# A change to a kernel

A Trainium2 kernel in raw Bass. Each change is traced through the code before it is run; then its result is given, and at the end why.

## The inputs

From the reference program:

~~~python
D_MODEL = 1024
BATCH = 1
SEQ = 128
DEPTH = 2
DEC_BATCH = 1
DEC_SEQ = 512
PAST_LEN = 128
GRID_W = 64
N_EVEN = (DEPTH + 1) // 2
N_ODD = DEPTH // 2
EPS = 1e-6
NEG_INF = -1e30
ROPE_BASE = 10000.0
ATTN_Q_BLOCK = 128
A_HEADS = 4
A_DK = 64
A_DV = 128
A_GATE_RANK = 16
A_GATE_TAU = 16.0
A_CHUNK = 64
B_HEADS = 8
B_Q_RANK = 256
B_KV_RANK = 256
B_NOPE = 64
B_ROPE = 64
B_V = 64
C_GROUPS = 4
C_GROUP_W = 128
C_WINDOWS = (2, 4, 8, 16)
D_HEADS = 8
D_KV_HEADS = 2
D_HEAD = 64
D_WINDOW = 128
D_BLOCK = 128
P_HEADS = 8
P_NKEYS = 128
P_EXPERTS = P_NKEYS * P_NKEYS
P_QDIM = 256
P_TOPK = 16
P_TOKEN_BLOCK = 128
EVEN_SPLIT = (A_HEADS * A_DK, A_HEADS * A_DK, A_HEADS * A_DV, A_HEADS * A_DV, A_GATE_RANK, A_GATE_RANK, B_Q_RANK, B_KV_RANK, B_ROPE)
EVEN_IN = sum(EVEN_SPLIT)
EVEN_MIX = A_HEADS * A_DV + B_HEADS * B_V
ODD_SPLIT = (C_GROUPS * C_GROUP_W, D_HEADS * D_HEAD, D_KV_HEADS * D_HEAD, D_KV_HEADS * D_HEAD)
ODD_IN = sum(ODD_SPLIT)
~~~

The reference program's inputs, by name, type and shape:

~~~text
x_prompt: float32 [1, 128, 1024]
x_sample: float32 [1, 512, 1024]
state_gla: float32 [1, 1, 2, 4, 64, 128]
cache_mla_ckv: float32 [1, 1, 128, 256]
cache_mla_krope: float32 [1, 1, 128, 64]
cache_win_kv: float32 [1, 1, 2, 128, 2, 64]
c: float32 [1, 1024]
c_ctx: float32 [1024]
g_norm: float32 [2, 2, 1024]
w_ada: float32 [2, 1024, 6144]
b_ada: float32 [2, 6144]
w_in_even: float32 [1, 1024, 2144]
w_gate_up: float32 [1, 2, 16, 256]
b_gate_up: float32 [1, 2, 256]
g_gla_out: float32 [1, 128]
g_mla_cq: float32 [1, 256]
g_mla_ckv: float32 [1, 256]
w_mla_uq: float32 [1, 256, 1024]
w_mla_uk: float32 [1, 256, 512]
w_mla_uv: float32 [1, 256, 512]
g_mla_qn: float32 [1, 128]
g_mla_kn: float32 [1, 128]
w_out_even: float32 [1, 1024, 1024]
w_in_odd: float32 [1, 1024, 1280]
w_pool: float32 [1, 4, 128, 128]
pool_scale: float32 [1, 512]
g_win_qn: float32 [1, 64]
g_win_kn: float32 [1, 64]
win_sink: float32 [1, 8]
w_out_odd: float32 [1, 1024, 1024]
peer_wq: float32 [2, 1024, 2048]
peer_subkeys: float32 [2, 8, 2, 128, 128]
peer_u: float32 [2, 16384, 1024]
peer_v: float32 [2, 16384, 1024]
~~~

## The kernel

This version passes the check below. Parts that the changes do not touch are left out, as marked.

~~~python
from contextlib import ExitStack
import numpy as np
import concourse.bass as bass
from concourse import mybir
F32 = mybir.dt.float32
U32 = mybir.dt.uint32
F32R = mybir.dt.float32r
BF16 = mybir.dt.bfloat16
ACT = mybir.ActivationFunctionType
ALU = mybir.AluOpType
AX = mybir.AxisListType
P = 128
D = 1024
KD = D // P
NT = 5
T = NT * P
EPS = 1e-6
LAYERS = 2
NH = 8
# ... lines 20 to 35 left out
ADA_TILES = 6 * D // P
ADA_NOW = 4
LATER = 2 * D // P
# ... lines 39 to 48 left out
MLA_SCALE = 128.0 ** -0.5
# ... lines 50 to 54 left out
C_ID, C_IOTA, C_CUM, C_REST, C_IND, C_SEL, C_ROPE, C_MASK = 0, 128, 256, 512, 768, 770, 1026, 1538
# ... lines 56 to 60 left out
def build_program(nc, a):
    ctx = ExitStack()
    with ctx:
# ... lines 64 to 77 left out
        hT = at_known_place("hT", [P, KD, T])
        gate = at_known_place("gate", [P, 2, 2, D])
        ring = at_known_place("ring", [P, 4, 4096])
# ... lines 81 to 85 left out
        sums = sb("sums", [P, NH])
# ... lines 87 to 98 left out
        ident = const[:, C_ID:C_ID + P]
# ... lines 100 to 120 left out
        idle = hT[:, :, :].rearrange("p k t -> p (k t)")
# ... lines 122 to 124 left out
        attT = attT.rearrange("p (r d q n) -> p r d q n", r=2, d=2, q=2)
        scan_cur = views(NT * EVEN_W + 2048, 512, 512)
        s_out = es.rearrange("p (d n) -> p d n", d=2)
        spare = ring[:, 2:4, :].rearrange("p a b -> p (a b)")
        upd = spare[:, 0:5120].rearrange("p (c d n) -> p c d n", c=10, d=2)
        qdT = spare[:, 5120:7680].rearrange("p (t q n) -> p t q n", t=NT, q=4)
# ... lines 131 to 137 stand in the diff
        kn_sq = [idle[:, 2560 + 512 * t:3072 + 512 * t] for t in range(NT)] + [wgu]
        kn_sq5 = idle[:, 2560:5120]
        latent_junk = arena[:, 15456:15712]
        ctx_ckv, ctx_kr = arena[:, 15968:16224], arena[:, 16224:16288]
        krr = arena[:, 13792:14176].rearrange("p (t n) -> p t n", t=6)
        krt = sq5[:, 0:384].rearrange("p (t n) -> p t n", t=6)
# ... lines 144 to 147 left out
        probs = [pe_[:, 3 + b, 0:1280].rearrange("p (h n) -> p h n", h=2) for b in range(2)]
        pT = pe_[:, 0, 0:1280].rearrange("p (i h n) -> p i h n", i=5, h=2)
# ... lines 150 to 153 left out
        soft_s = spare[:, 0:4096].rearrange("p (b h n) -> p b h n", b=2, h=4)
        probsT = spare[:, 4096:6144].rearrange("p (i h n) -> p i h n", i=4, h=4)
        turned_by = spare[:, 6144:6656].rearrange("p (h n) -> p h n", h=4)
        kT6 = spare[:, 6656:7424]
# ... lines 158 to 177 left out
        h_lo = rounded("h_lo", [P, KD, T], "hT", 0)
# ... lines 179 to 196 left out
        h_flat = hT[:, :, :].rearrange("p k t -> p (k t)")
# ... lines 198 to 200 left out
        row_idx = vecs[:, S_CKV:S_CKV + P].bitcast(U32)
        row_gate, row_act, row_dots, row_scale = (vecs[:, S_CKV + at:S_CKV + at + n]
                                                  for at, n in ((128, P), (256, P), (384, BODY_JOBS), (448, 8)))
        row_scale = row_scale.rearrange("p (b k) -> p b k", b=2)
        names = """
        const_in vecs_in x_in bias_in0 bias_in1 slot_in0 slot_in1
# ... lines 207 to 213 stand in the diff
        kn_ready idx_ready row_in0 row_in1 row_in2 row_in3 row_used dots_copied dots_done scale_ready
        gate_in gate_exp pick_ready pick_full pick_free cols_ready hot_ready g_full g_free stage_out0 stage_out1
        v_in0 v_in1 act_in g_in act_made act_led act_ready v_led v_split v_done o_full acc_zero
        now_in0 now_in1 now_done now_ready
        cond_in cond_ready next_in next_summed next_done next_bias_in next_ready rows_out
        out_state out_cache out_y chain_v chain_a
        """.split()
        sem = {n: ctx.enter_context(nc.semaphore(n)) for n in names}
        total = {}
        class Turn:
# ... lines 224 to 228 left out
            def due(self, name, step=1):
                return sem[name], self.next(name) * step
# ... lines 231 to 233 left out
            def give(self, ins, name):
                ins.then_inc(sem[name], 1)
                total[name] = total.get(name, 0) + 1
                self.eng.wait_ge(sem[name], total[name])
            def link(self, ins):
                self.give(ins, self.chain)
        def bc(ap, n, at):
            ap = ap.unsqueeze(at)
            shape = [int(s) for s in ap.shape]
            shape[at] = n
            return ap.broadcast_to(shape)
# ... lines 245 to 265 left out
        mla_units = [(i, qt, j) for i, qt in enumerate(query_tiles) for j in range(4)]
# ... lines 267 to 279 left out
        def _(pe):
            me = Turn(pe)
            mm = nc.tensor.matmul
            tr = nc.tensor.transpose
# ... lines 284 to 293 left out
            def copied():
                pe.wait_ge(sem["d_free"], me.n["d_full"])
                pe.wait_ge(sem["a_free"], me.n["a_full"])
            last_stream = ["d_full"]
            def open_d():
                n = me.next("d_full") - 1
                me.after("d_free", n - 1)
                last_stream[0] = "d_full"
                return bank[n % 2]
# ... lines 303 to 316 left out
            def ada():
                row_at = {}
                def spread(n):
                    row = ada_rows[0:2, 512 * (n % 2):512 * (n % 2) + 512]
                    pe.wait_ge(sem["d_free"], row_at[n])
# ... lines 322 to 324 left out
                    last.then_inc(sem["d_full"], 1)
                pe.wait_ge(*me.due("silu_done"))
                pe.wait_ge(sem["const_in"], 16)
                for n in range(ADA_NOW):
# ... lines 329 to 331 left out
                    modulation(out, w, bias_rows[0:1, half],
                               (sem[f"bias_in{n % 2}"], 16 * (n // 2 + 1))).then_inc(sem["d_full"], 1)
# ... lines 334 to 338 left out
            def turn_norm(t, s):
                pe.wait_ge(*me.due("xn_ready"))
# ... lines 341 to 345 left out
                if s and t == 1:
                    pe.wait_ge(sem["d_free"], me.n["d_full"] - 1)
                    pe.wait_ge(sem["a_free"], me.n["a_full"] - 1)
# ... lines 349 to 353 left out
            def project(chunks):
                copied()
                for n, (_, w) in enumerate(chunks):
                    weights = slot()[:, 0:KD * w].rearrange("p (k n) -> p k n", k=KD)
                    for t in range(NT):
                        to_d = (n * NT + t) % 2 == 0 and n != 2
# ... lines 360 to 363 left out
                        last.then_inc(sem["d_full" if to_d else "a_full"], 1)
                    slot_done()
                mark(("proj", layer[0]))
            def gla():
                copied()
                pe.wait_ge(sem["wgu_in"], 16)
                for tiles in ((0, 1, 2, 3), (4,)):
# ... lines 371 to 373 left out
                    last.then_inc(sem["d_full"], 1)
                pe.wait_ge(sem["d_free"], me.n["d_full"])
                for t in range(NT):
                    mm(open_d()[:, :], glT[0:33, P * t:P * (t + 1)], wgu[0:33, :],
                       start=True, stop=True).then_inc(sem["d_full"], 1)
                def decays(t):
                    pe.wait_ge(*me.due("la_ready"))
                    for mats in (cum, rest):
# ... lines 382 to 385 left out
                        last.then_inc(sem["a_full"], 1)
# ... lines 387 to 391 left out
                    last.then_inc(sem["a_full"], 1)
                    mark(("exps", t))
                decays(0)
                for t in range(NT):
# ... lines 396 to 399 left out
                    pe.wait_ge(*me.due("exps_mul"))
# ... lines 401 to 431 left out
                    last.then_inc(sem["d_full"], 1)
# ... lines 433 to 449 left out
                def turn_latent(kt):
                    pe.wait_ge(*((sem["ckv_ready"], kt + 1) if kt < NT else (sem["ctx_in"], 32)))
# ... lines 452 to 455 left out
                    last.then_inc(sem["a_full"], 1)
                    turned_at[kt] = me.n["a_full"]
                def keys_and_values(kt):
                    if kt + 1 < 6:
                        turn_latent(kt + 1)
                    pe.wait_ge(sem["a_free"], turned_at[kt])
                    for wk in (w_uk, w_uv):
                        out = open_a()
                        for k in range(2):
                            last = mm(out[:, :], ckvT[kt % 2][:, P * k:P * (k + 1)], wk[:, k, :], start=(k == 0), stop=(k == 1))
                        last.then_inc(sem["a_full"], 1)
                turn_latent(0)
                for kt in range(3):
                    keys_and_values(kt)
                pe.wait_ge(*me.due("s_ready"))
# ... lines 471 to 475 left out
                for t in range(NT):
                    pe.wait_ge(*me.due("oa_ready"))
                    out = open_a()
                    for h in range(4):
                        last = tr(out[:, P * h:P * (h + 1)], pe_[:, t, P * h:P * (h + 1)], ident)
                    last.then_inc(sem["a_full"], 1)
                mark("oa")
            def mla():
                w_uq = ring[:, 1, 0:2048].rearrange("p (k n) -> p k n", k=2)
                latent_at = {}
                def query_step(name, i):
                    if name == "turn_latent":
                        pe.wait_ge(sem["ckv_ready"], NT + i + 1)
                        out = open_a()
                        for k in range(2):
                            at = CQ0 + P * k
                            last = tr(out[:, P * k:P * (k + 1)], pe_[:, query_tiles[i], at:at + P], ident)
                        last.then_inc(sem["a_full"], 1)
                        latent_at[i] = me.n["a_full"]
                    elif name == "products":
                        pe.wait_ge(sem["a_free"], latent_at[i])
                        for half in range(2):
                            out = open_d()
                            for k in range(2):
                                last = mm(out[:, :], ckvT[0][:, P * k:P * (k + 1)], w_uq[:, k, 512 * half:512 * half + 512],
                                          start=(k == 0), stop=(k == 1))
                            last.then_inc(sem["d_full"], 1)
                        if i == NT - 1:
                            slot_done()
                    elif name == "turn":
                        pe.wait_ge(*me.due("q_ready"))
                        turn_heads(qk)
                        mark(("query", i))
                def turn_heads(src):
                    for g in range(2):
                        out = open_a()
                        for h in range(4):
                            last = tr(out[:, P * h:P * (h + 1)], src[:, P * (4 * g + h):P * (4 * g + h + 1)], ident)
                        last.then_inc(sem["a_full"], 1)
                query_step("turn_latent", 0)
                query_step("products", 0)
                for kt in range(6):
                    pe.wait_ge(*me.due("k_ready"))
                    turn_heads(kq[kt % 2])
                    mark(("keys", kt))
                freed[item[0] - 2] = ("a_full", me.n["a_full"])
# ... lines 522 to 526 left out
                def scores(u):
                    i, qt, j = mla_units[u]
                    if j == 0:
                        pe.wait_ge(sem["a_free"], marks[("query", i)]["a_full"])
                    for h in (2 * j, 2 * j + 1):
                        if head[0] >= 2:
                            pe.wait_ge(sem["p_ready"], head[0] - 1)
                        head[0] += 1
                        out = open_heads().rearrange("p a b -> p (a b)")
                        q_lhs = qT[i % 2][:, P * h:P * (h + 1)]
                        for at, n in (((0, P),) if qt == 0 else ((P, 512), (P + 512, P))):
                            to = at - P if qt else 0
                            last = mm(out[:, to:to + n], q_lhs, kT[:, h, at:at + n], start=True, stop=True)
                        last.then_inc(sem["s_full"], 1)
                def open_heads():
                    n = me.next("s_full") - 1
# ... lines 543 to 561 stand in the diff
                    i, qt, j = mla_units[u]
                    pe.wait_ge(sem["d_free"], turned[u]["d_full"])
                    pe.wait_ge(sem["a_free"], turned[u]["a_full"])
                    out = open_a()
                    tiles = key_tiles(qt)
# ... lines 567 to 584 stand in the diff
                band = w[:, 0:3072].rearrange("p (g b n) -> p g b n", g=4, b=6)
                w_pool = w[:, 3072:3584].rearrange("p (g n) -> p g n", g=4)
                for g in range(4):
                    xc = [po_[:, t, XC0 + P * g:XC0 + P * (g + 1)] for t in range(NT)]
                    near = {0: [(0, 0)], 1: [(1, 1), (2, 5)], 2: [(1, 4), (2, 2), (3, 5)],
                            3: [(2, 4), (3, 2), (4, 5)], 4: [(3, 4), (4, 3)]}
                    out = open_d()
                    mm(out[:, 0:P], xc[0], band[:, g, 0, :], start=True, stop=True).then_inc(sem["d_full"], 1)
                    out = open_d()
                    for t in range(1, NT):
                        for i, (u, b) in enumerate(near[t]):
                            last = mm(out[:, P * (t - 1):P * t], xc[u], band[:, g, b, :],
                                      start=(i == 0), stop=(i == len(near[t]) - 1))
                    last.then_inc(sem["d_full"], 1)
                    pe.wait_ge(sem["d_free"], me.n["d_full"])
                    for at, n in ((0, 512), (512, P)):
                        mm(open_a()[:, 0:n], w_pool[:, g, :], yT[:, g % 2, at:at + n],
                           start=True, stop=True).then_inc(sem["a_full"], 1)
                slot_done()
                pe.wait_ge(*me.due("k_ready"))
                pe.wait_ge(sem["kvctx_in"], 32)
                for tiles in ((0, 1, 2, 3), (4, 5)):
                    out = open_a()
                    for i, kt in enumerate(tiles):
                        src = po_[:, kt, KD0:KD0 + P] if kt < NT else kctx
                        last = tr(out[:, P * i:P * (i + 1)], src, ident)
                    last.then_inc(sem["a_full"], 1)
                for qt in range(NT):
                    pe.wait_ge(*me.due("q_ready"))
                    out = open_a()
                    for i in range(4):
                        last = tr(out[:, P * i:P * (i + 1)], po_[:, qt, QD0 + P * i:QD0 + P * (i + 1)], ident)
                    last.then_inc(sem["a_full"], 1)
                copied()
                def scores(u):
# ... lines 620 to 622 left out
                    part = slice(64 * v, 64 * v + 64)
                    local = [t for t in window_tiles(qt) if t < NT]
                    for h in range(4):
                        q_lhs = qT5[part, qt, P * h:P * (h + 1)]
                        n = P * len(local)
                        last = mm(pair[:, h, 0:n], q_lhs, kT6[part, P * local[0]:P * (local[-1] + 1)], start=True, stop=True)
                        if qt:
                            last = mm(pair[:, h, n:n + P], q_lhs, kT6[part, P * 5:P * 6], start=False, stop=True,
                                      skip_group_check=True)
                    last.then_inc(sem["s_full"], 1)
                def turn(u):
                    qt, v = units[u]
                    pe.wait_ge(*me.due("turn_ready"))
                    for i in range(len(window_tiles(qt))):
                        out = open_d()
                        for h in range(4):
                            last = mm(out[:, P * h:P * (h + 1)], soft_s[:, u % 2, h, P * i:P * (i + 1)], turned_by[:, h, :],
                                      start=True, stop=True)
                        last.then_inc(sem["d_full"], 1)
                def product(u):
                    qt, v = units[u]
                    pe.wait_ge(sem["d_free"], me.n["d_full"])
                    out = open_a()
                    tiles = window_tiles(qt)
                    for r in range(2):
                        for i, kt in enumerate(tiles):
                            vals_ = po_[:, kt, VD0 + 64 * v:VD0 + 64 * v + 64] if kt < NT else vctx[:, 64 * v:64 * v + 64]
                            last = mm(out[64 * r:64 * r + 64, 0:256].rearrange("p (h n) -> p h n", h=2), vals_,
                                      probsT[:, i, r::2, :], start=(i == 0), stop=(i == len(tiles) - 1))
                    last.then_inc(sem["a_full"], 1)
# ... lines 653 to 659 left out
            def out_project():
                copied()
                mark(("heads", layer[0]))
                for n in range(2):
                    w = slot().rearrange("p (k n) -> p k n", k=KD)
                    for t in range(NT):
# ... lines 666 to 668 left out
                        last.then_inc(sem["d_full"], 1)
# ... lines 670 to 770 left out
            for l in range(LAYERS):
# ... lines 772 to 774 left out
                if l:
                    pe.wait_ge(sem["x_done"], NT + 3)
# ... lines 777 to 789 left out
        def _(act):
            me = Turn(act, "chain_a")
            do = nc.scalar.activation
            link, give = me.link, me.give
            def take_a():
                n = me.next("a_full")
                act.wait_ge(sem["a_full"], n)
                return bank[2 + (n - 1) % 2]
            def copy_a(dst, w=512, func=ACT.Copy, **how):
                out = take_a()
                src = out[0:int(dst.shape[0]), 0:w]
                if len(dst.shape) == 3:
                    src = src.rearrange("p (k n) -> p k n", k=int(dst.shape[1]))
                give(do(dst, src, func, **how), "a_free")
            def signal(name):
                act.sem_inc(sem[name], 1)
            def root(n, at):
                act.wait_ge(*me.due("var_ready"))
                give(do(stat[:, at:at + n], stat[:, at:at + n], ACT.Sqrt), "std_ready")
            def conditions(l):
                act.wait_ge(sem["cond_in"], 32 * (l + 1))
                for c in range(2):
                    do(cond_row[c], cond_row[c], ACT.Silu).then_inc(sem["cond_ready"], 1)
            def norm_sum(t):
                give(do(junk, x[:, t, :], ACT.Square, accum_out=stat[:, t:t + 1]), "ss_ready")
            def evac_norm(s, t):
                if t == 0:
                    act.wait_ge(*me.due("mods_done"))
# ... lines 818 to 823 left out
                if s:
                    do(R(h_hi[:, 4:8, P * t:P * (t + 1)]), hT[:, 4:8, P * t:P * (t + 1)], ACT.Copy).then_inc(sem["h_led"], 1)
                if s and t == 1:
                    copy_a(h_row[:, 512:1024])
            def split_wq(l, g):
                act.wait_ge(sem[f"wq_in{g % 2}"], 16 * (l * N_SUB // 2 + g // 2 + 1))
                do(R(wq_hi[g % 2][:, :]), wq_raw[g % 2], ACT.Copy).then_inc(sem["wq_led"], 1)
            def second_norm(l):
# ... lines 832 to 837 left out
                for t in range(NT + 2):
                    if t < NT:
                        act.wait_ge(*me.due("x_done"))
# ... lines 841 to 845 left out
            def project(chunks, dst):
                for n, (at, w) in enumerate(chunks):
                    for t in range(NT):
                        if not ((n * NT + t) % 2 == 0 and n != 2):
                            copy_a(dst[:, t, at:at + w], w, ACT.Silu if at == R0 and dst is pe_ else ACT.Copy)
            def gla():
                me.after("d_free", marks[("proj", 0)]["d_full"])
                eps = const[:, C_EPS:C_EPS + 1]
                for n, at in enumerate((CKV0, CQ0)):
                    for t in range(NT):
                        link(do(latent_junk, pe_[:, t, at:at + 256], ACT.Square, accum_out=stat[:, 50 + NT * n + t:51 + NT * n + t]))
                give(do(stat[:, 50:60], stat[:, 50:60], ACT.Sqrt, bias=eps, scale=1.0 / 256), "std_ready")
                for t in range(NT):
                    act.wait_ge(*me.due("z_part"))
                    z = zb[t % 2]
                    link(do(z, z, ACT.Exp, scale=-1.0))
                    give(do(z, z, ACT.Ln, bias=1.0), "z_exp")
                def decays(t):
                    eb, en, es = exps[t % 2]
                    out = take_a()
                    do(eb, out[:, :], ACT.Exp)
                    give(do(en, out[:, :], ACT.Exp, scale=-1.0), "a_free")
                    out = take_a()
                    give(do(es, out[:, :], ACT.Exp), "a_free")
                    out = take_a()
                    give(do(decay[:, t].rearrange("p d q c -> p (d q c)"), out[:, 0:8], ACT.Exp), "a_free")
                decays(0)
                for t in range(NT):
                    if t + 1 < NT:
                        decays(t + 1)
                    copy_a(kiT)
                def turned_latent(kt):
                    if kt < 6:
                        copy_a(ckvT[kt % 2], 256)
                def keys_and_values(kt):
                    turned_latent(kt + 1)
                    out = take_a()
                    do(kn[kt], out[:, :], ACT.Copy)
                    give(do(kn_sq[kt], out[:, :], ACT.Square), "a_free")
                    signal("kn_ready")
                    copy_a(vals[kt])
                turned_latent(0)
                for kt in range(3):
                    keys_and_values(kt)
# ... lines 890 to 893 left out
                for t in range(NT):
                    copy_a(hT[:, 0:4, P * t:P * (t + 1)], scale=vecs[:, S_GO:S_GO + 1])
            def mla():
                def query_step(name, i):
                    if name == "turn_latent":
                        copy_a(ckvT[0], 256)
                    elif name == "products":
                        root(8, 24)
                    elif name == "turn":
                        for g in range(2):
                            copy_a(qT[i % 2][:, 512 * g:512 * g + 512])
                query_step("turn_latent", 0)
                act.wait_ge(*me.due("var_ready"))
                give(do(k_root, k_root, ACT.Sqrt), "std_ready")
                query_step("products", 0)
                for kt in range(6):
                    for g in range(2):
                        copy_a(kT[:, 4 * g:4 * g + 4, P * kt:P * (kt + 1)])
# ... lines 912 to 915 left out
                def soften(u):
                    i, qt, j = mla_units[u]
                    n = P * len(key_tiles(qt))
                    for r in range(2):
                        h = 2 * j + r
                        act.wait_ge(*me.due("m_ready"))
                        at = 2 * ((marks["scores"]["s_full"] + head[0]) % 2)
                        head[0] += 1
                        out = pair[:, at:at + 2, :].rearrange("p a b -> p (a b)")
                        give(do(probs[u % 2][:, r, 0:n], out[:, 0:n], ACT.Exp, bias=stat[:, 32 + h:33 + h],
                                scale=MLA_SCALE, accum_out=sums[:, h:h + 1]), "p_ready")
                soften(0)
                soften(1)
# ... lines 929 to 937 stand in the diff
                act.wait_ge(*me.due("var_ready"))
                do(stat[:, 50:60], stat[:, 50:60], ACT.Sqrt)
                give(do(sums40, sums40, ACT.Sqrt), "std_ready")
                for g in range(4):
                    scale = vecs[:, S_PS + g:S_PS + g + 1]
                    for at, n in ((0, 512), (512, P)):
                        copy_a(hT[:, g, at:at + n], n, scale=scale)
                copy_a(kT6[:, 0:512])
                copy_a(kT6[:, 512:768], 256)
                for qt in range(NT):
                    copy_a(qT5[:, qt, :])
                def soften(u):
                    qt, v = units[u]
                    n = P * len(window_tiles(qt))
                    act.wait_ge(*me.due("m_ready"))
                    for h in range(4):
                        s_ = soft_s[:, u % 2, h, 0:n]
                        do(s_, s_, ACT.Exp, bias=stat[:, 32 + 4 * (u % 2) + h:33 + 4 * (u % 2) + h],
                           accum_out=sums[:, 4 * (u % 2) + h:4 * (u % 2) + h + 1])
                    at = 4 * (u % 2)
                    give(do(sinks[:, at:at + 4], sinks[:, at:at + 4], ACT.Exp), "p_ready")
                soften(0)
                soften(1)
                for u, (qt, v) in enumerate(units):
                    copy_a(hT[:, 4 + 2 * v:6 + 2 * v, P * qt:P * (qt + 1)], 256)
                    if u + 2 < len(units):
                        soften(u + 2)
            def split_u(b, n):
                act.wait_ge(sem[f"u_in{b}"], (n + (3 - b)) * 4)
                do(R(u_hi[b][:, :]), u_raw[b], ACT.Copy).then_inc(sem["u_led"], 1)
            def gelu(b, n):
# ... lines 969 to 971 left out
                do(act_raw[b // 2][:, b % 2, :], unit_act[b], ACT.Gelu).then_inc(sem["gelu_done"], 1)
            def lead_act(b, n):
                for half in range(2):
                    rows = slice(2 * half, 2 * half + 2)
                    act.wait_ge(sem["act_made"], (n - 1) * 2 + (half + 1))
                    do(R(act_hi[b][:, rows, :]), act_in[:, rows, :], ACT.Copy).then_inc(sem["act_led"], 1)
            def lead_v(b, n, raw):
                for half in range(2):
                    cols_ = slice(2 * D * half, 2 * D * (half + 1))
                    act.wait_ge(sem[f"v_in{half}"], n * 16)
                    do(R(v_hi[b][:, cols_]), raw[:, cols_], ACT.Copy).then_inc(sem["v_led"], 1)
# ... lines 983 to 985 left out
            def retrieve(l):
# ... lines 987 to 989 left out
                for g in range(N_SUB):
                    for half, (at, w) in enumerate(HALVES):
                        act.wait_ge(sem["q_full"], 2 * (g0 + g) + half + 1)
                        ins = do(qsT[:, g % 2, at:at + w], query_bank(g, half)[:, 0:w], ACT.Copy)
# ... lines 994 to 1002 left out
                    do(scs[:, g % 2, :, :].rearrange("p t n -> p (t n)"), score_act[:, 0:T], ACT.Copy).then_inc(sem["sc_ready"], 1)
                    split_u((n + 4) % N_U, n0 + n + 4)
                for n in range(LEAD, MATRIX):
# ... lines 1006 to 1008 left out
                    if n == LEAD + 5:
                        act.wait_ge(*me.due("gate_in"))
                        give(do(fin_v, fin_v, ACT.Exp), "gate_exp")
                with act.Fori(0, TURNS) as i:
                    for k in range(BODY):
# ... lines 1014 to 1016 left out
                        for m in range(job_at[k], job_at[k + 1]):
# ... lines 1018 to 1021 left out
                            do(stage[:, f % 2, :, at:at + 4], onehot_act[m % 4].rearrange("p (q j) -> p j q", q=4),
                               ACT.Copy).then_inc(sem["g_free"], 1)
                for n in range(TAIL, NEXP):
# ... lines 1025 to 1027 left out
                    if n == TAIL:
                        act.wait_ge(sem["dots_copied"], TURNS * (l + 1))
                        do(row_act, row_act, ACT.Gelu).then_inc(sem["dots_done"], 1)
# ... lines 1031 to 1052 left out
            for l in range(LAYERS):
                if l == 0:
                    act.wait_ge(sem["x_in"], 16)
                for t in range(NT):
                    if l:
                        act.wait_ge(*me.due("x_done"))
# ... lines 1059 to 1074 left out
        def _(sp):
# ... lines 1076 to 1091 left out
            for l in range(LAYERS):
                first = 0 if l == 0 else per_layer[0]
                if l:
                    sp.wait_ge(sem["x_done"], 2 * NT)
# ... lines 1096 to 1201 left out
            sp.wait_ge(sem["x_done"], 4 * NT)
# ... lines 1203 to 1206 left out
        def _(pool):
# ... lines 1208 to 1246 left out
            pool.wait_ge(sem["ckv_ready"], 1)
            pool.dma_start(a["ckv"], pe_[:, 0, CKV0:CKV0 + 256]).then_inc(sem["out_cache"], 16)
            pool.dma_start(a["kr"], pe_[:, 0, KR0:KR0 + 64]).then_inc(sem["out_cache"], 16)
            for l in range(LAYERS):
                if l == 1:
                    pool.wait_ge(sem["x_done"], 2 * NT)
# ... lines 1253 to 1256 left out
                    pool.wait_ge(sem["k_ready"], 7)
                    pool.dma_start(a["win"][0], po_[:, 0, KD0:KD0 + P]).then_inc(sem["out_cache"], 16)
                    pool.dma_start(a["win"][1], po_[:, 0, VD0:VD0 + P]).then_inc(sem["out_cache"], 16)
                pool.wait_ge(sem["x_done"], NT * (2 * l + 1))
# ... lines 1261 to 1284 left out
        def _(dve):
# ... lines 1286 to 1289 left out
            def take_d():
                n = me.next("d_full")
                dve.wait_ge(sem["d_full"], n)
                return bank[(n - 1) % 2]
# ... lines 1294 to 1305 left out
            def inverse_root(ss):
                dve.wait_ge(*me.due("std_ready"))
# ... lines 1308 to 1315 left out
                    give(V.tensor_copy(ada_rows[0:2, 512 * (n % 2):512 * (n % 2) + 512], out[0:2, :]), "d_free")
# ... lines 1317 to 1337 left out
            def later_mods():
                dve.wait_ge(sem["next_bias_in"], 16)
                own = next_col[:, LATER:ADA_TILES, :]
# ... lines 1341 to 1344 left out
            def prepare(t):
                dve.wait_ge(*me.due("ss_ready"))
                rstd(stat[:, t:t + 1], D)
                give(ts(xn[t], x[:, t, :], stat[:, t:t + 1], None, ALU.mult), "xn_ready")
            def split_h(t):
                here = slice(P * t, P * (t + 1))
                tt(R(h_lo[:, :, here]), hT[:, :, here], h_hi[:, :, here], ALU.subtract).then_inc(sem["h_split"], 1)
            def evac_norm(s, t):
# ... lines 1353 to 1358 left out
                if s:
                    here = slice(P * t, P * (t + 1))
                    link(V.tensor_copy(R(h_hi[:, 0:4, here]), hT[:, 0:4, here]))
                    dve.wait_ge(*me.due("h_led"))
# ... lines 1363 to 1366 left out
                        give(V.tensor_copy(h_row[:, 0:512], out[:, :]), "d_free")
# ... lines 1368 to 1377 left out
                            give(V.tensor_copy(dst[:, t, at:at + w], out[:, 0:w]), "d_free")
# ... lines 1379 to 1381 left out
            def gla():
# ... lines 1383 to 1386 left out
                    give(V.tensor_copy(glT[0:32, at:at + n], out[0:32, 0:n]), "d_free")
                def gates(t):
                    dve.wait_ge(*me.due("z_exp"))
# ... lines 1390 to 1413 left out
                    give(V.tensor_copy(qdT[:, t, :, :], out[:, :].rearrange("p (q n) -> p q n", q=4)), "d_free")
# ... lines 1415 to 1431 left out
                    give(V.tensor_copy(pt[:, 0:512], out[:, :]), "d_free")
                me.after("a_free", marks["gla_tiles"]["a_full"])
# ... lines 1434 to 1469 left out
            def rope_into(dst, src, t, heads):
# ... lines 1471 to 1475 left out
                for b in range(2):
                    if heads == 1:
                        link(tt(t5[:, 0, :, b, :], s5[:, 0, :, 1 - b, :], n4[:, :, b, :], ALU.mult))
                    else:
                        link(tt(t5[:, :, :, b, :], s5[:, :, :, 1 - b, :], bc(n4[:, :, b, :], heads, 1), ALU.mult))
                t3 = tmp.rearrange("p (h n) -> p h n", h=heads)
                link(tt(dst, src, bc(cos, heads, 1), ALU.mult))
                link(tt(dst, dst, t3, ALU.add))
            def latents(t):
                if t == 0:
                    inverse_root(stat[:, 50:60])
                parts = [(kt, CKV0, S_CKV, kt) for kt in range(NT)] + [(qt, CQ0, S_CQ, NT + qt) for qt in query_tiles]
                for tile, at, gain, col in parts[2 * t:2 * t + 2]:
                    src = pe_[:, tile, at:at + 256]
                    give(stt(src, src, stat[:, 50 + col:51 + col], vecs[:, gain:gain + 256], ALU.mult, ALU.mult),
                         "ckv_ready")
            def key_ropes():
# ... lines 1493 to 1498 left out
                link(tt(krr[:, 0:NT], kr5, bc(gain, NT, 1), ALU.mult))
                link(tt(krr[:, NT], ctx_kr, gain, ALU.mult))
                turned, tmp = krr[:, 1:NT], krt[:, 0:4]
                s5, t5, n5 = (ap.rearrange("p t (a b n) -> p t a b n", a=2, b=2) for ap in (turned, tmp, rope[:, :, 1, :]))
# ... lines 1503 to 1505 left out
                link(tt(turned, turned, rope[:, :, 0, :], ALU.mult))
                link(tt(turned, turned, tmp, ALU.add))
                own = vecs[:, S_QN:S_QN + 64]
                link(tt(own, own, vecs[:, S_KN:S_KN + 64], ALU.mult))
            def mla():
# ... lines 1511 to 1513 left out
                def query_step(name, i):
                    if name == "products":
                        if i:
                            me.after("a_full", marks[("query", i - 1)]["a_full"])
                        for half in range(2):
                            out = take_d()
                            give(V.tensor_copy(qk[:, 512 * half:512 * half + 512], out[:, :]), "d_free")
# ... lines 1521 to 1524 left out
                    elif name == "weigh":
                        inverse_root(stat[:, 24:32])
                        link(tt(qk3, qk3, bc(g_qn, NH, 1), ALU.mult))
                        link(tt(qk3, qk3, bc(stat[:, 24:32], P, 2), ALU.mult))
                    elif name == "rotate":
                        if query_tiles[i]:
                            rope_into(qk3[:, :, 64:128], qk3[:, :, 64:128], query_tiles[i], NH)
                        signal("q_ready")
# ... lines 1533 to 1535 left out
                link(tt(k_root6, k_root6, bc(stat[:, 17:23], NH, 2), ALU.add))
# ... lines 1537 to 1539 left out
                for kt in range(6):
                    if kt >= 2:
                        me.after("a_full", marks[("keys", kt - 2)]["a_full"])
                    k3 = kq[kt % 2].rearrange("p (h n) -> p h n", h=NH)
                    r3 = bc(k_root6[:, kt], 64, 2)
                    tt(k3[:, :, 0:64], kn[kt].rearrange("p (h n) -> p h n", h=NH), r3, ALU.mult)
                    give(tt(k3[:, :, 64:128], bc(krr[:, kt], NH, 1), r3, ALU.mult), "k_ready")
# ... lines 1547 to 1550 left out
                def biggest(u):
                    i, qt, j = mla_units[u]
                    n = P * len(key_tiles(qt))
                    for h in (2 * j, 2 * j + 1):
                        out = take_s().rearrange("p a b -> p (a b)")
                        link(V.tensor_reduce(stat[:, 32 + h:33 + h], out[:, 0:n], AX.X, ALU.max))
                        give(ts(stat[:, 32 + h:33 + h], stat[:, 32 + h:33 + h], -MLA_SCALE, None, ALU.mult), "m_ready")
                def weigh(u):
                    j = mla_units[u][2]
                    for r in range(2):
# ... lines 1561 to 1582 stand in the diff
                k_sq, q_sq = head_sq[:, 0:640], head_sq
                k_stat, q_stat = stat[:, 50:60], sums40
                k_stat3, q_stat3 = k_stat.rearrange("p (t v) -> p t v", t=NT), q_stat.rearrange("p (t h) -> p t h", t=NT)
                link(tt(k_sq.rearrange("p (t v n) -> p t v n", t=NT, v=2), k5, k5, ALU.mult))
                link(V.tensor_reduce(k_stat, k_sq.rearrange("p (m n) -> p m n", n=64), AX.X, ALU.add))
                link(tt(q_sq.rearrange("p (t h n) -> p t h n", t=NT, h=NH), q5, q5, ALU.mult))
# ... lines 1589 to 1591 left out
                def pooled(g):
                    out = take_d()
                    give(V.tensor_copy(yT[:, g % 2, 0:P], out[:, 0:P]), "d_free")
                    out = take_d()
                    give(V.tensor_copy(yT[:, g % 2, P:T], out[:, :]), "d_free")
                pooled(0)
                dve.wait_ge(*me.due("std_ready"))
                link(V.reciprocal(k_stat, k_stat))
                link(V.reciprocal(q_stat, q_stat))
                link(tt(k5, k5, bc(bc(vecs[:, S_WKN:S_WKN + 64], 2, 1), NT, 1), ALU.mult))
                link(tt(k5, k5, bc(k_stat3, 64, 3), ALU.mult))
# ... lines 1603 to 1605 left out
                signal("k_ready")
                pooled(2)
                link(tt(q5, q5, bc(bc(vecs[:, S_WQN:S_WQN + 64], NH, 1), NT, 1), ALU.mult))
                pooled(3)
                link(tt(q5, q5, bc(q_stat3, 64, 3), ALU.mult))
                for t in range(NT):
                    if t:
                        rope_into(q5[:, t], q5[:, t], t, NH)
                    signal("q_ready")
                def biggest(u):
# ... lines 1616 to 1622 left out
                    neg, own = stat[:, 32 + at:36 + at], sinks[:, at:at + 4]
# ... lines 1624 to 1626 left out
                    for i, (col, w, m_at) in enumerate(parts):
                        ins = stt(s_[:, :, col:col + w], pair[:, :, col:col + w], WIN_SCALE,
                                  bc(wmask[:, m_at:m_at + w], 4, 1), ALU.mult, ALU.add)
# ... lines 1630 to 1635 left out
                    give(tt(own, sink, neg, ALU.add), "m_ready")
                def weigh(u):
                    at = 4 * (u % 2)
                    dve.wait_ge(*me.due("p_ready"))
                    link(tt(sums[:, at:at + 4], sums[:, at:at + 4], sinks[:, at:at + 4], ALU.add))
                    link(V.reciprocal(sums[:, at:at + 4], sums[:, at:at + 4]))
                    give(tt(turned_by, bc(ident, 4, 1), bc(sums[:, at:at + 4], P, 2), ALU.mult), "turn_ready")
# ... lines 1643 to 1645 left out
                for u, (qt, v) in enumerate(units):
                    for i in range(len(window_tiles(qt))):
                        out = take_d()
                        give(V.tensor_copy(probsT[:, i, :, :].rearrange("p h n -> p (h n)"), out[:, :]), "d_free")
# ... lines 1650 to 1717 left out
            def retrieve(l):
# ... lines 1719 to 1772 left out
                dve.wait_ge(*me.due("gate_exp"))
# ... lines 1774 to 1990 left out
    ins = {
        "const": constants(),
        "vecs": vecs,
        "x": cat([v["x_prompt"][0], v["x_sample"][0]], 0),
        "w_gu": w_gu,
        "state_in": v["state_gla"][0, 0].reshape(2, 2, 2, 64, P).transpose(3, 0, 2, 1, 4),
# ... lines 1997 to 2015 left out
    for n, (at, w) in enumerate(EVEN_CHUNKS):
        ins[f"w_in0_{n}"] = slabs(w_even[:, at:at + w])
    for n, (at, w) in enumerate(ODD_CHUNKS):
# ... lines 2019 to 2021 left out
    ins = {k: np.ascontiguousarray(x) for k, x in ins.items()}
# ... lines 2023 to 2032 left out
~~~

## The check

Each version is built for the chip and then run in the instruction-level simulator with its race detector on. The run must end, and the outputs must be finite and agree with the reference within bounds. A version can fail by a data race, a semaphore race, a deadlock, NaN or inf, wrong values, a read of memory that it has not written, or a refusal by the build. The simulator fills memory that was never written with NaN and refuses most reads of bytes that still belong to an earlier tile.

## Change 1, to the kernel above

~~~diff
--- before.py
+++ after.py
@@ -131,7 +131,7 @@
         s_in = spare[:, 7680:8192].rearrange("p (d n) -> p d n", d=2)
         decay = sb("decay", [P, NT, 2, 2, 2])
         kT = spare[:, 0:6144].rearrange("p (h n) -> p h n", h=NH)
-        mla_turned_by = spare[:, 6144:6400].rearrange("p (h n) -> p h n", h=2)
+        heads_out = [spare[:, 6144 + P * b:6144 + P * (b + 1)] for b in range(2)]
         ckvT = [kiT[:, 256 * b:256 * b + 256] for b in range(2)]
         vals = [eb, en] + [row[:, at:at + 512] for row in (h_row, cond_row0) for at in (0, 512)]
         kn = [pe_[:, t, 512:1024] for t in range(NT)] + [arena[:, 15456:15968]]
@@ -207,7 +207,7 @@
         wgu_in s_in_in ctx_in kvctx_in subk_in
         silu_done gates_in mods_done ss_ready var_ready std_ready xn_ready
         z_part z_exp la_ready exps_mul ctx_state s_ready oa_ready turn_ready
-        ckv_ready k_ready q_ready m_ready p_ready x_done
+        sums_ready ckv_ready k_ready q_ready m_ready p_ready x_done
         d_full d_free a_full a_free s_full s_free
         h_led h_split wq_in0 wq_in1 wq_led wq_split q_full q_copied sc_full sc_ready sc_free
         u_in0 u_in1 u_in2 u_in3 u_led u_split h_full gelu_done spill0 spill1
@@ -543,19 +543,18 @@
                     if head[0] <= 2:
                         me.after("s_free", n - 1)
                     return pair[:, 2 * (n % 2):2 * (n % 2) + 2, :]
-                turned = {}
+                turned, products_at = {}, {}
                 def turn(u):
                     i, qt, j = mla_units[u]
-                    pe.wait_ge(*me.due("turn_ready"))
+                    pe.wait_ge(sem["p_ready"], 2 * (u + 1))
                     n = len(key_tiles(qt))
                     for at in ((4, 0, 2) if qt else (0,)):
-                        to_d = at < 4
+                        to_d = at == 0
                         out = open_d() if to_d else open_a()
                         for k in range(at, min(at + 2, n)):
                             for h in range(2):
                                 to = P * (2 * (k - at) + h)
-                                last = mm(out[:, to:to + P], probs[u % 2][:, h, P * k:P * (k + 1)], mla_turned_by[:, h, :],
-                                          start=True, stop=True)
+                                last = tr(out[:, to:to + P], probs[u % 2][:, h, P * k:P * (k + 1)], ident)
                         last.then_inc(sem["d_full" if to_d else "a_full"], 1)
                     turned[u] = dict(me.n)
                 def product(u):
@@ -567,18 +566,25 @@
                     for r in range(2):
                         h = 2 * j + r
                         for k, kt in enumerate(tiles):
-                            last = mm(out[64 * r:64 * r + 64, 0:P], vals[kt][:, 64 * h:64 * h + 64], pT[:, k, r, :],
+                            last = mm(out[:, 64 * r:64 * r + 64], pT[:, k, r, :], vals[kt][:, 64 * h:64 * h + 64],
                                       start=(k == 0), stop=(k == len(tiles) - 1))
                     last.then_inc(sem["a_full"], 1)
+                    products_at[u] = me.n["a_full"]
+                def turn_product(u):
+                    pe.wait_ge(sem["a_free"], products_at[u])
+                    tr(open_d()[:, 0:P], heads_out[u % 2], ident).then_inc(sem["d_full"], 1)
                 scores(0)
                 scores(1)
                 for u in range(len(mla_units)):
                     turn(u)
                     if u + 2 < len(mla_units):
                         scores(u + 2)
+                    if u:
+                        turn_product(u - 1)
                     product(u)
                     for step in query_steps.get(u, ()):
                         query_step(*step)
+                turn_product(len(mla_units) - 1)
             def odd():
                 copied()
                 w = slot()
@@ -929,9 +935,15 @@
                 for u, (i, qt, j) in enumerate(mla_units):
                     if qt:
                         copy_a(pT[:, 4, :, :], 256)
+                        copy_a(pT[:, 2:4, :, :].rearrange("p i h n -> p (i h n)"))
                     if u + 2 < len(mla_units):
                         soften(u + 2)
-                    copy_a(hT[:, 4 + j, P * qt:P * (qt + 1)], P)
+                    out = take_a()
+                    act.wait_ge(*me.due("sums_ready"))
+                    for r in range(2):
+                        half, h = slice(64 * r, 64 * r + 64), 2 * j + r
+                        ins = do(heads_out[u % 2][:, half], out[:, half], ACT.Copy, scale=sums[:, h:h + 1])
+                    give(ins, "a_free")
                     for step in query_steps.get(u, ()):
                         query_step(*step)
             def odd():
@@ -1561,22 +1573,27 @@
                         dve.wait_ge(*me.due("p_ready"))
                         signal("s_free")
                     own = sums[:, 2 * j:2 * j + 2]
-                    link(V.reciprocal(own, own))
-                    give(tt(mla_turned_by, bc(ident, 2, 1), bc(own, P, 2), ALU.mult), "turn_ready")
+                    give(V.reciprocal(own, own), "sums_ready")
+                def turned_product(u):
+                    i, qt, j = mla_units[u]
+                    out = take_d()
+                    give(V.tensor_copy(hT[:, 4 + j, P * qt:P * (qt + 1)], out[:, 0:P]), "d_free")
                 biggest(0)
                 biggest(1)
                 weigh(0)
                 for u, (i, qt, j) in enumerate(mla_units):
-                    for at in range(0, 4 if qt else 1, 2):
-                        out = take_d()
-                        w = 512 if qt else 256
-                        give(V.tensor_copy(pT[:, at:at + w // 256, :, :].rearrange("p i h n -> p (i h n)"), out[:, 0:w]), "d_free")
+                    out = take_d()
+                    w = 512 if qt else 256
+                    give(V.tensor_copy(pT[:, 0:w // 256, :, :].rearrange("p i h n -> p (i h n)"), out[:, 0:w]), "d_free")
                     if u + 1 < len(mla_units):
                         weigh(u + 1)
                     if u + 2 < len(mla_units):
                         biggest(u + 2)
+                    if u:
+                        turned_product(u - 1)
                     for step in query_steps.get(u, ()):
                         query_step(*step)
+                turned_product(len(mla_units) - 1)
             def odd():
                 k5 = po_[:, :, KD0:KD0 + P].rearrange("p t (v n) -> p t v n", v=2)
                 q5 = po_[:, :, QD0:QD0 + 512].rearrange("p t (h n) -> p t h n", h=NH)
~~~

### Trace

1. The diff in order.
 - `mla_turned_by` (spare 6144:6400) becomes `heads_out`, two 128-column buffers on the same bytes.
 - `sums_ready` is a new semaphore.
 - PE `turn(u)` waits on `p_ready` instead of `turn_ready`, uses `tr` with `ident`, and sends tiles 2 and 3 to an A bank.
 - PE `product` swaps its operands: queries on partitions, 64 columns per head.
 - PE `turn_product(u-1)` is new: it transposes `heads_out` into a D bank.
 - ACT copies `pT[:, 2:4]` and scales the product into `heads_out` by `sums`.
 - DVE stops building the diagonal, signals `sums_ready`, copies one D bank of `pT`, and writes `hT[:, 4 + j]`.

2. `heads_out` bytes. Buffer 0 is spare 6144:6272 and buffer 1 is 6272:6400, exactly the old `mla_turned_by`; `kT` ends at 6144. The earlier tenant `qdT` (5120:7680) is read in `gla`, earlier on PE than any MLA product. Lines for the ring loads are left out, but the extent is unchanged. ACT writes both halves before PE reads: `slice(64 * r, 64 * r + 64)` covers 0:128.

3. `turn(u)` count. `soften` gives `p_ready` once per head, two per unit, so 2, 4, ... fits `2 * (u + 1)`. The base is zero, as `pe.wait_ge(sem["p_ready"], head[0] - 1)` already assumes. Unit 0 waits 2, unit 10 waits 22. Does dropping `turn_ready` unbalance later uses? `odd` uses `me.due` on PE and `give` through `total` on DVE; both lose the same number.

4. Shapes in `turn`. For qt nonzero, the scores span 640 columns, five tiles. at=4 gives one tile, 256 columns, A; at=0 gives 512, D; at=2 gives 512, A. ACT takes 256 into `pT[:, 4]`, then 512 into `pT[:, 2:4]`, matching PE's order. For qt=0 there is one tile, 256 columns, D, and DVE uses `w = 256`. `tr` writes fp32 into disjoint columns of one 2 KiB bank with no accumulation between them. The Trainium skill's PSUM page says a later `first_mm` clears bits and leaves earlier data alone.

5. Is `probs[u % 2]` overwritten by `soften(u+2)` while `turn(u)` reads? With qt nonzero, ACT has already taken the at=2 bank, PE's last. With qt=0 there is no A bank, but `soften(u+2)` waits on `m_ready` from `biggest(u+2)`, which DVE runs after `take_d()` of turn(u). Ordered in both cases.

6. `pT` reuse. New ACT writes to `pT[:, 2:4]` for u might meet product(u-1) still reading. They wait on `a_full` of turn(u), which follows product(u-1) on PE, and the skill's TensorE page states that matmuls complete in program order. The same bytes held `kn[0]` (pe_ row 0, 512:1024), read by DVE before `k_ready`, well before `m_ready`. product(u) waits `d_free` and `a_free` at `turned[u]`, so all five tiles are in place.

7. `product`. lhsT is `pT[:, k, r, :]` (128 keys by 128 queries), rhs 64 columns; output is 128 by 64. The two heads are two groups in one bank, but r=0 finishes its last tile before r=1 starts, so the clear by r=1 harms no open sum. Columns 0:64 and 64:128 are both written.

8. ACT scale. `sums[:, h]` is written by `accum_out`, inverted by DVE after both `p_ready` waits, then `sums_ready` rises once per unit; ACT's `me.due("sums_ready")` counts one per unit. Is it rewritten too soon? Unit u+4 shares columns 2j, and its `soften` is issued at iteration u+2, after iteration u's reads ended with `give`. Each unit gets its own reciprocal. A `[P,1]` scale with `ACT.Copy` is a form already used for `S_GO`.

9. `heads_out` handover. `turn_product(u-1)` waits `a_free >= products_at[u-1]`; that increment is on the r=1 ACTIVATE, and the r=0 one precedes it on ACT's strict FIFO. Overwriting: ACT writes buffer u%2 after product(u)'s `a_full`; PE issued turn_product(u-2) at iteration u-1, earlier than product(u). So the read is complete. The last unit is drained after the loop on both PE and DVE.

10. D order. PE at u: turn(u), turn_product(u-1), then query products. DVE at u: pT copy, `turned_product(u-1)`, then query steps. u=0 skips it on both sides. A order: PE issues at=4, at=2, product, query; ACT takes them so. Counts match one for one.

11. Is there a cycle? turn(u) may open two A banks while product(u-1) is pending: the second waits for product(u-1) to be freed. ACT frees it after `soften(u+1)`, needing `biggest(u+1)`, which DVE does at iteration u-1 from scores(u+1), issued at PE iteration u-1. `sums_ready` for u-1 comes from `weigh(u-1)` at DVE iteration u-2. scores(u+2) needs `p_ready` up to 2u+4, which is soften(u+1). turn_product(u-1) then needs ACT's iteration u-1. DVE waiting in `turned_product(u-1)` has already given `m_ready` for u+2. Every edge points backward.

12. `hT[:, 4 + j]` now comes from DVE. These bytes held `kn_sq`, read by DVE earlier in its own queue with `link`. `out_project` starts with `copied()`, which waits `d_free` for every `d_full`, the last turn_product included. The transpose gives rows 64r as head 2j+r, the same layout as the old product wrote. Scaling each query row by its reciprocal sum equals the old diagonal.

13. The riskiest access is `heads_out`, written by ACT and read by PE one unit later; `pe.wait_ge(sem["a_free"], products_at[u])` and PE's program order close it both ways. No fault was found in the printed lines; the remaining risk sits in the omitted query and ring lines. The forecast is that the kernel passes.

Verdict before the run: it passes the check (chance of passing: 88 in 100).

### Result

The version passed the check. It also gave the right result on a Trainium2 chip.

## Why change 1 passed

A near version failed with a data race:

~~~text
RaceCondition: Single-core race (core 0)
WRITE(ring) without proper synchronization with prior op READ(ring) which is PE instruction #9115, but this WRITE is only synchronized with PE instructions through #9110.
Prior Instruction I-5664 :  PE Matmult wait:S[d_free]>=123 out=[dt.float32@bank0_set:[[512, 128], [1, 128]]] in=[dt.float32@ring_set+14336:[[16384, 128], [1, 128]], dt.float32@ring_set+8192:[[16384, 128], [1, 128]]] start_tensor_calc=True stop_tensor_calc=True tile_size=(128, 128) tile_position=(0, 0) 
[cut]
~~~

From that version to this one:

~~~diff
--- before.py
+++ after.py
@@ -208,5 +208,5 @@
         silu_done gates_in mods_done ss_ready var_ready std_ready xn_ready
         z_part z_exp la_ready exps_mul ctx_state s_ready oa_ready turn_ready
-        ckv_ready k_ready q_ready m_ready p_ready x_done
+        sums_ready ckv_ready k_ready q_ready m_ready p_ready x_done
         d_full d_free a_full a_free s_full s_free
         h_led h_split wq_in0 wq_in1 wq_led wq_split q_full q_copied sc_full sc_ready sc_free
@@ -940,5 +940,5 @@
                         soften(u + 2)
                     out = take_a()
-                    act.wait_ge(*me.due("turn_ready"))
+                    act.wait_ge(*me.due("sums_ready"))
                     for r in range(2):
                         half, h = slice(64 * r, 64 * r + 64), 2 * j + r
@@ -1574,5 +1574,5 @@
                         signal("s_free")
                     own = sums[:, 2 * j:2 * j + 2]
-                    give(V.reciprocal(own, own), "turn_ready")
+                    give(V.reciprocal(own, own), "sums_ready")
                 def turned_product(u):
                     i, qt, j = mla_units[u]
~~~

The easiest place to break was the pairing of a shared counter. Change 1 takes PE's `me.due("turn_ready")` out of the MLA `turn`, but `odd` still uses that name: DVE gives it through the shared `total`, and PE waits on its own `me.n`. The new name `sums_ready` lets DVE and ACT pair 20 times in MLA without touching `turn_ready`. Both sides of `turn_ready` therefore start `odd` at 0, and PE's waits for 1 to 10 match the increments of `odd`'s `weigh`.

The near version gave the MLA reciprocal under `turn_ready`. That left the semaphore at 20 when `odd` began, while PE waited only for 1 to 10, so none of those waits held.

The message fits. `spare` begins at ring element 8192, so `ring_set+14336` is spare 6144, which is `turned_by` head 0, and `ring_set+8192` is the start of `soft_s`. These are the operands of `mm` in `odd`'s `turn`. The racing write is cut from the message; it is likely a DVE `turned_by` write or a write to `soft_s`.

The rule comes from the code: `due` counts per engine, `give` counts globally, so every increment of a name needs its wait on each engine that later waits for that name through `due`.

The trace in hindsight. The forecast was right. Step 3 decided it: with `turn_ready` gone from MLA on both DVE and PE, "both lose the same number", 20 each, so `odd` stays paired. That is exactly what the near version broke. Steps 8 to 10 close the `sums_ready` and `heads_out` handovers with correct counts. Step 12's DVE read of `kn_sq` rests on left-out lines, as do parts of step 2 on the ring loads and the body of `open_a` behind step 11; the pass settles those for the simulator, and the chip's right result was reported too.

To carry over. When a change moves a semaphore's wait from one engine to another, follow that name to its later uses: where waits count per engine and increments count globally, an engine that skips waits finds its later ones already met.
